# A change to a kernel

A Trainium2 kernel in raw Bass. Each change is traced through the code before it is run; then its result is given, and at the end why.

## The inputs

From the reference program:

~~~python
D_MODEL = 1024
BATCH = 1
SEQ = 512
DEPTH = 1
ATTN_HEADS = 8
HEAD_DIM = 64
ATTN_WIDTH = ATTN_HEADS * HEAD_DIM
MOBA_BLOCK = 256
MOBA_TOPK = 3
MOBA_QCHUNK = 128
REL_BUCKETS = 32
REL_MAX_DISTANCE = 2048
GMLP_WIDTH = D_MODEL // 2
GMLP_GROUPS = 8
GMLP_GROUP_DIM = GMLP_WIDTH // GMLP_GROUPS
GMLP_CHUNK = 128
PEER_HEADS = 8
PEER_NKEYS = 128
PEER_EXPERTS = PEER_NKEYS * PEER_NKEYS
PEER_QDIM = 128
PEER_HALF = PEER_QDIM // 2
PEER_TOPK = 16
PEER_TOKCHUNK = 128
IN_WIDTH = 3 * ATTN_WIDTH + 2 * GMLP_WIDTH + 2 * D_MODEL
NORM_EPS = 1e-6
NEG_INF = -1e30
kernel_name = "hybrid_moba_gmlp_peer_block"
_drawn_inputs = setup_inputs
def setup_inputs(seed: int = 0) -> dict:
    key = jax.random.key(seed)
    ks = jax.random.split(key, 24)
    f32 = jnp.float32
    L = DEPTH
    def nrm(k, shape, scale):
        return jax.random.normal(k, shape, f32) * scale
    return {
        "x": nrm(ks[0], (BATCH, SEQ, D_MODEL), 1.0),
        "c": nrm(ks[1], (BATCH, D_MODEL), 1.0),
        "ada_w": nrm(ks[2], (L, D_MODEL, 6 * D_MODEL), 0.5 * D_MODEL ** -0.5),
        "ada_b": nrm(ks[3], (L, 6 * D_MODEL), 0.02),
        "pre_g1": 1.0 + nrm(ks[4], (L, D_MODEL), 0.02),
        "post_g1": 1.0 + nrm(ks[5], (L, D_MODEL), 0.02),
        "w_in": nrm(ks[6], (L, D_MODEL, IN_WIDTH), D_MODEL ** -0.5),
        "gmlp_ln_g": 1.0 + nrm(ks[7], (L, GMLP_WIDTH), 0.02),
        "gmlp_ln_b": nrm(ks[8], (L, GMLP_WIDTH), 0.02),
        "gmlp_w_s": nrm(ks[9], (L, GMLP_GROUPS, GMLP_CHUNK, GMLP_CHUNK), GMLP_CHUNK ** -0.5),
        "gmlp_b_s": 1.0 + nrm(ks[10], (L, GMLP_GROUPS, GMLP_CHUNK), 0.02),
        "rel_bias": nrm(ks[11], (REL_BUCKETS, ATTN_HEADS), 0.5),
        "w_branch_attn": nrm(ks[12], (L, ATTN_WIDTH, D_MODEL), ATTN_WIDTH ** -0.5),
        "w_branch_gmlp": nrm(ks[13], (L, GMLP_WIDTH, D_MODEL), GMLP_WIDTH ** -0.5),
        "w_out": nrm(ks[14], (L, D_MODEL, D_MODEL), D_MODEL ** -0.5),
        "pre_g2": 1.0 + nrm(ks[15], (L, D_MODEL), 0.02),
        "post_g2": 1.0 + nrm(ks[16], (L, D_MODEL), 0.02),
        "peer_w_query": nrm(ks[17], (L, D_MODEL, PEER_HEADS * PEER_QDIM), D_MODEL ** -0.5),
        "peer_sub_keys": nrm(ks[18], (L, 2, PEER_NKEYS, PEER_HALF), PEER_HALF ** -0.5),
        "peer_u": nrm(ks[19], (L, PEER_EXPERTS, D_MODEL), D_MODEL ** -0.5),
        "peer_v": nrm(ks[20], (L, PEER_EXPERTS, D_MODEL), D_MODEL ** -0.5),
    }
def setup_inputs(seed=0):
    import zlib
    import numpy as np
    out = dict(_drawn_inputs(seed))
    spreads = {}
    factors = {'gmlp_ln_g': 3.466, 'gmlp_ln_b': 3.648, 'gmlp_b_s': 2.87, 'post_g2': 8.0}
    for name, (base, spread) in spreads.items():
        noise = np.random.default_rng([zlib.crc32(name.encode()), seed]).standard_normal(out[name].shape)
        drawn = base * np.exp(spread * noise) if base else spread * noise
        out[name] = jnp.asarray(drawn.astype(out[name].dtype))
    for name, factor in factors.items():
        out[name] = (out[name] * factor).astype(out[name].dtype)
    return out
~~~

## The kernel

This version passes the check below. Parts that the changes do not touch are left out, as marked.

~~~python
from contextlib import ExitStack
import math
import numpy as np
import concourse.bass as bass
from concourse import mybir
P = 128
D = 1024
S = 512
NT = S // P
KD = D // P
HALF = 512
H, DH = 8, 64
# ... lines 13 to 16 left out
PH, NK, QD = 8, 128, 128
TOPK = 16
# ... lines 19 to 23 left out
U32 = mybir.dt.uint32
# ... lines 25 to 32 left out
SLOT = {block: (n + 1) % 2 for n, block in enumerate(BLOCKS[:N_IN])}
# ... lines 34 to 53 left out
GRP, XGRP = 4, 2
EXTRA = (1, 3)
PART = 3
ROWS = GRP + XGRP
DT = NT - 1
EX = P // 2
DS = DT * P - EX
STEP = 4
N_STEP = NK // STEP
RUN, AHEAD_AT = 16, 9
N_RUN = NK // RUN
BEGUN = 2
BEGUN_WITH = {61 + 2 * n: (n // 4, n % 4) for n in range(8)}
def is_ahead(c):
    return c % RUN == AHEAD_AT
def computed(n, c):
    runs, rest = divmod(c, RUN)
    return n * (RUN - 1) + (runs * (RUN - 1) + rest - (rest > AHEAD_AT))
def begun_early(n, c):
    return isinstance(n, int) and n == 0 and c < BEGUN
def split(n, c):
    return computed(n, c) - BEGUN
def turn(n, c):
    return n * (RUN // STEP) + (c // STEP + 1)
def u_turn(n, c):
    runs, rest = divmod(c, RUN)
    fewer = int(rest % STEP == AHEAD_AT % STEP)
    return n * (RUN // STEP - fewer) + (runs * (RUN // STEP - fewer) + rest // STEP + 1 - fewer * (rest > AHEAD_AT))
# ... lines 82 to 87 stand in the diff
    n = np.arange(2 * S) - (P - 1)
    exact = BUCKETS // 2
    nf = np.maximum(n, exact).astype(np.float32)
    large = exact + (np.log(nf / np.float32(exact)) / np.float32(math.log(MAX_DIST / exact))
                     * np.float32(BUCKETS - exact)).astype(np.int32)
    b = np.where(n < exact, n, np.minimum(large, BUCKETS - 1))
    hot = (np.arange(BUCKETS)[:, None] == b[None, :]) & (n >= 0)[None, :]
    return np.concatenate([hot, (n < 0)[None, :]]).astype(np.float32)
def beside(m):
    return fillers(4 + 3 * m, 7 + 3 * m)
def heads_of_bank(t):
    return 2 if t == 0 else 4
def in_order(h, i):
    return 8 * (h // 2) + 2 * i + h % 2 + 1
LATE_COLS = [("col", 1), ("col", 3)]
def begun(pairs):
    return [job for p in pairs if jobs_of(p)[1] for job in jobs_of(p)[0]]
JOBS, PLACES, _used = {}, {}, [0] * 8
def place(jobs, some):
    for n, job in enumerate(jobs):
        JOBS.setdefault(job, len(JOBS))
        b = some[n % len(some)]
        PLACES[job] = (b, _used[b])
        _used[b] += 1
# ... lines 112 to 136 left out
_rest = [("mT", t, f) for t in range(2) for f in range(2)] + [("y", 0, f) for f in range(2)] \
    + [("mT", t, f) for t in range(2, NT) for f in range(2)] + [("y", 1, f) for f in range(2)] \
    + [("h2T", 0, f) for f in range(2)] + [("pq", 0, 0), ("pq", 0, 1), ("sc", 0, 0), ("pq", 0, 2), ("sc", 0, 1)] \
    + [("pq", 0, 3), ("sc", 0, 2)] + [("h2T", 1, f) for f in range(2)] + [("sc", 0, 3)] \
    + [("pq", 1, f) for f in range(2)] + [("sc", 1, q) for q in range(4)] \
    + [("y", t, f) for t in range(2, NT) for f in range(2)] \
    + [("kT", 0)] + [("h2T", 2, f) for f in range(2)] + [("pq", 2, f) for f in range(2)] + [("h2T", 3, f) for f in range(2)]
place(_rest, HIGH + LOW)
BESIDE = [("sc", 2, q) for q in range(4)] + [("pq", 3, f) for f in range(2)] \
    + [("sc", 3, q) for q in range(4)] + [("kT", t) for t in range(1, DT)]
# ... lines 147 to 155 left out
def build(nc, x, c, ada_w, ada_b, rows_g, w_in, ln_gb, w_s, b_s, rel, w_branch, w_out, w_query, keys,
  u_exp, u_by_key, v_exp, hot, ident_in, anti_in, out):
    bias_dram = nc.dram_tensor("bias_scratch", [H, 2 * S], F32, kind="Internal").ap()
    ctx = ExitStack()
    with ctx:
# ... lines 161 to 192 left out
        kT = at("kT", 143.5, [P, NT, S])
# ... lines 194 to 198 left out
        ya_raw, yg_raw = kT, zu
# ... lines 200 to 211 left out
        h2T = at("h2T", 119.5, [P, KD, S])
# ... lines 213 to 215 left out
        top_i = at("top_i", 172, [P, 2 * PH, TOPK], U32)
# ... lines 217 to 229 left out
        def places_of(t):
            m = early if t == 0 else late
            return m[:, 0:384].bitcast(U32).rearrange("p (n h k) -> p n h k", n=3, h=PH), \
                m[:, 1024:1280].rearrange("p (n k) -> p n k", n=2 * PH)
        def digits_of(t):
            m = early if t == 0 else late
            words = m[:, 0:1024].bitcast(U32).rearrange("p (n k) -> p n k", n=4)
# ... lines 237 to 239 left out
        h2_hi = at("h2_hi", split_at, [P, KD, DS], F32R)
        h2_lo = at("h2_lo", split_at + 10, [P, KD, DS], F32R)
        picksT = at("picksT", 178.5, [P, 3, DS])
        h2x = at("h2x", 203.5, [P, D])
        idx_by = at("idx_by", 182.25, [P, NK // GRP, ROWS], U32)
# ... lines 245 to 251 left out
        hot2 = [at(f"hot2_{r}", kb, [P, 4, P]) for r, kb in enumerate((24, 26, 171.5, 32))]
# ... lines 253 to 257 left out
        w_row = at("w_row", 131.5, [P, STEP, DS])
# ... lines 259 to 262 left out
        gel = at("gel", 169.5, [P, 2, DS])
        gated = at("gated", 172.5, [P, 2, DS])
        g_both = at("g_both", 177, [P, 2, DS, 2], F32R)
# ... lines 266 to 269 left out
        a_out = [at(f"a_out{s}", 28 + 1.25 * s, [P, DS]) for s in range(3)]
        a_early = at("a_early", 32.5, [P, DS])
        h2T_kept = at("h2T_kept", 0, [P, KD, DS])
        gel_begun = [at(f"gel_begun{c}", 12 + 1.25 * c, [P, DS]) for c in range(BEGUN)]
# ... lines 274 to 279 left out
        idx_u, idx_v = tiny[:, 0:ROWS].bitcast(U32), tiny[:, ROWS:2 * ROWS].bitcast(U32)
# ... lines 281 to 317 left out
        def stored(eng, *jobs):
            for b, n in last_of(jobs).items():
                eng.wait_ge(bank_free[b], n)
        def multiplied(eng, *jobs):
            for b, n in last_of(jobs).items():
                eng.wait_ge(bank_full[b], n)
        def group(kind):
            return [j for j in JOBS if j[0] == kind]
# ... lines 326 to 343 left out
        merged, x_new, h2_ready, idx_ready = (sem(n) for n in ("merged", "x_new", "h2_ready", "idx_ready"))
        wq_in, expd_ready, h2_hi_done, h2_lo_done, picks_ready, hot1_act, hot2_pool, hots_dve, apart_done = (
            sem(n) for n in ("wq_in", "expd_ready", "h2_hi_done", "h2_lo_done", "picks_ready", "hot1_act",
# ... lines 347 to 359 left out
        h2x_in, ex_ready, ex_in, ex_placed = (sem(n) for n in ("h2x_in", "ex_ready", "ex_in", "ex_placed"))
# ... lines 361 to 372 left out
        DS_GROUPS = P // 4
        ALL_GROUPS = DS // 4
        v_rows_by = v_exp.rearrange("(i b) d -> b i d", b=NK)
        class Blocks:
            def __init__(self, array, axis):
                self.array, self.axis = array, axis
            def __getitem__(self, b):
                at_b = slice(b, b + 1) if isinstance(b, int) else bass.ds(b, 1)
# ... lines 381 to 385 left out
        a_dram = nc.dram_tensor("a_scratch", [N_RUN, P, DS], F32, kind="Internal").ap()
# ... lines 387 to 389 left out
        def pair_done(eng, p):
            jobs, _, last = jobs_of(p)
            if last:
                multiplied(eng, jobs[-1])
# ... lines 394 to 412 left out
        def _(sp):
# ... lines 414 to 463 left out
            multiplied(sp, *group("pv"))
            for t in range(NT):
                sp.dma_start(xr[:, t, :], x[0, t * P:(t + 1) * P, :]).then_inc(x_in[t], 16)
            multiplied(sp, *group("ba"), *group("bg"))
# ... lines 468 to 484 left out
            def load_gates(q, b):
                sp.dma_start(w_row[:, q, 0:DS - EX].rearrange("p (t n) -> p t n", t=SPLIT), w_rows[b]).then_inc(w_row_in[q], 16)
            def store_gates(t):
                sp.wait_ge(w_staged, DS_GROUPS * (t + 1))
# ... lines 489 to 502 left out
            sp.dma_start(h2T_kept, h2T[:, :, 0:DS]).then_inc(x_saved, 16)
            sp.wait_ge(scores_read, NT)
            for half in range(2):
                sp.dma_start(h2x[half * EX:(half + 1) * EX], h2[SPLIT][EX:P]).then_inc(h2x_in, 16)
            sp.wait_ge(picks_ready, SPLIT + 1)
            sp.wait_ge(ex_ready, 1)
            for half in range(2):
                rows, cut = slice(half * EX, (half + 1) * EX), slice(half * EX, (half + 1) * EX)
                sp.dma_start(ex_picks[rows, 0], starts[EX:P, cut]).then_inc(ex_in, 16)
                sp.dma_start(ex_picks[rows, 1], picks[SPLIT][EX:P, 2, cut]).then_inc(ex_in, 16)
# ... lines 513 to 517 left out
            sp.wait_ge(w_staged, DS_GROUPS * 2)
# ... lines 519 to 535 left out
            with sp.Fori(0, N_RUN - 1) as n:
# ... lines 537 to 552 left out
        def _(pool):
# ... lines 554 to 566 left out
            stored(pool, ("ext", 0), ("ext", 1))
            pool.dma_start(bias_dram, ext).then_inc(bias_out, 16)
            pool.wait_ge(bias_out, 16)
            multiplied(pool, *group("xT"))
# ... lines 571 to 581 left out
            multiplied(pool, *group("ba"))
# ... lines 583 to 585 left out
            pool.memset(one, 1.0).then_inc(pool_const, 1)
            link(pool.iota(lane_i, pattern=[[1, P]], base=0, channel_multiplier=0))
            pool.tensor_copy(lane, lane_i).then_inc(pool_const, 1)
            for k, t in NORMS[2 * NT:3 * NT]:
                norm(k, t)
            def gather(n, part, table, rows, ix, ix_set, landed):
                slots = slice(part * PART, (part + 1) * PART)
                at_n = slice(n, n + 1) if isinstance(n, int) else bass.ds(n, 1)
                pool.tensor_copy(ix[:, slots], idx_by[:, at_n, slots].rearrange("p o s -> p (o s)")).then_inc(ix_set[part], 1)
                pool.wait_ge(ix_set[part], n + 1)
                pool.nop().then_inc(pool_passed, 1)
                for s in range(part * PART, (part + 1) * PART):
                    pool.indirect_dma_start(out=rows[s], out_offset=None, in_=table,
                                            in_offset=bass.IndirectOffsetOnAxis(ap=ix[:, s:s + 1], axis=0))\
                        .then_inc(landed[part], 16)
            def gather_u(n, part):
                gather(n, part, u_exp, u_rows, idx_u, idx_u_set, u_rows_in)
            def gather_v(n, part):
                gather(n, part, v_exp, v_rows, idx_v, idx_v_set, v_rows_in)
            def gate_rows(n, g, to, token, some):
                slots = 2 if len(some) == 4 else 4
                if not isinstance(g, int) or g >= 2:
                    pool.wait_ge(w_full, g - (slots - 1))
                    pool.nop().then_inc(pool_passed, 1)
                if not isinstance(n, int) or n:
                    pool.wait_ge(hot2_pool, n)
                    pool.nop().then_inc(pool_passed, 1)
                if isinstance(token, int):
                    four = picksT[:, 1:3, token:token + 4]
                else:
                    pool.tensor_copy(four_picks, picksT[:, 1:3, bass.ds(token, 4)]).then_inc(picks_copied, 1)
                    pool.wait_ge(picks_copied, n + (1 - EARLY))
                    pool.nop().then_inc(pool_passed, 1)
                    four = four_picks
                for j in some:
                    ins = pool.tensor_scalar(to[:, j], lane, four[:, 0, j:j + 1], four[:, 1, j:j + 1],
                                             ALU.is_equal, ALU.mult)
                ins.then_inc(hot2_pool, 1)
            pool.wait_ge(pool_const, 2)
            stored(pool, ("kT", 0))
# ... lines 626 to 636 stand in the diff
            for part in range(2):
                gather_u(0, part)
            pool.wait_ge(x_saved, 16 * NT)
            pool.wait_ge(a_early_full, N_RUN)
            pool.wait_ge(a_full, BEGUN)
            gather_v(0, 0)
            pool.wait_ge(gated_done, BEGUN)
            gather_v(0, 1)
            def next_rows(n):
                for part in range(2):
                    pool.wait_ge(u_rows_used[part], n + 1)
                    pool.nop().then_inc(pool_passed, 1)
                    gather_u(n + 1, part)
                for part in range(2):
                    pool.wait_ge(v_rows_used[part], n + 1)
                    pool.nop().then_inc(pool_passed, 1)
                    gather_v(n + 1, part)
            with pool.Fori(0, N_STEP - 1) as n:
                next_rows(n)
            pool.wait_ge(y_squared, 1)
            link(pool.tensor_scalar(y_sq[:, 2 * DT:2 * DT + 1], y_sq[:, 2 * DT:2 * DT + 1], 1.0, D * EPS,
                                    ALU.mult, ALU.add))
            pool.tensor_tensor(y_rstd[:, DT:DT + 1], y_sq[:, 2 * DT:2 * DT + 1], mhalf, ALU.pow).then_inc(y_normed, 1)
            for t in range(DT):
# ... lines 661 to 665 left out
        def _(pe):
# ... lines 667 to 704 left out
            def pair(p, some=range(4)):
# ... lines 706 to 708 left out
                hi, lo = w_hi[hi_slot(p)], ring_lo[:, SLOT[block], 2 * q:2 * q + 2]
# ... lines 710 to 718 left out
                for j, job in enumerate(jobs):
# ... lines 720 to 723 left out
                    for c in range(2):
                        high, low = rows[c]
                        if block[0] == "in" and block[1] < 2:
                            terms = [(hi[:, c, cut], high), (hi[:, c, cut], low), (lo[:, c, cut], high)]
                        else:
                            terms = [(high[:, cut], hi[:, c]), (high[:, cut], lo[:, c]), (low[:, cut], hi[:, c])]
# ... lines 730 to 736 left out
            def logits(m, some):
                for i in some:
                    w = P * (i + 1)
                    o = [start("s", 2 * m + e, i) for e in range(2)]
                    for e in range(2):
                        rows = slice(DH * e, DH * e + DH)
                        full(pe.matmul(o[e][:, 0:w], qT[rows, m, i * P:(i + 1) * P], kT[rows, m, 0:w],
# ... lines 744 to 770 left out
            stored(pe, *[("in", b, j) for b in range(3) for j in range(4)])
# ... lines 772 to 782 left out
            def values(m):
                stored(pe, *[("pT", 2 * m + e, i) for e in range(2) for i in range(NT)])
# ... lines 785 to 820 left out
            def mixer_out(t):
                stored(pe, ("mT", t, 0), ("mT", t, 1))
# ... lines 823 to 831 left out
            stored(pe, ("mT", 1, 0), ("mT", 1, 1))
# ... lines 833 to 836 left out
            def h2_across(t):
                pe.wait_ge(h2_ready, t + 1)
                for f in range(2):
                    transposes(("h2T", t, f), [h2[t][:, (4 * f + k) * P:(4 * f + k + 1) * P] for k in range(4)])
            def query(t, n):
                f, j = divmod(n, heads_of_bank(t))
                o = start("pq", t, f) if j == 0 else bank("pq", t, f)
                for k in range(KD):
                    last = pe.matmul(o[:, j * P:(j + 1) * P], wq[:, n // 4, k, n % 4 * P:(n % 4 + 1) * P],
                                     h2T[:, k, t * P:(t + 1) * P], start=(k == 0), stop=(k == KD - 1))
                if j == heads_of_bank(t) - 1:
                    full(last, "pq", t, f)
            def match_keys(t, some=range(4)):
                for f in sorted({2 * q // heads_of_bank(t) for q in some}):
                    stored(pe, ("pq", t, f))
# ... lines 852 to 857 left out
            def picks_across(t):
                pe.wait_ge(picks_ready, t + 1)
                transposes(("kT", t), [picks[t][:, a, :] for a in range(3)])
            def across(t):
                h2_across(t)
                stored(pe, ("h2T", t, 0), ("h2T", t, 1))
            h2_across(0)
            mixer_part(1, 1, range(2, KD))
            stored(pe, ("h2T", 0, 0), ("h2T", 0, 1))
# ... lines 867 to 874 left out
            stored(pe, ("h2T", 1, 0), ("h2T", 1, 1))
# ... lines 876 to 880 left out
            picks_across(0)
# ... lines 882 to 885 left out
            stored(pe, *[j for j in JOBS if j not in BESIDE and JOBS[j] >= JOBS["h2T", 3, 1] - 7])
            def spread(g, place, ones, gates):
                if isinstance(g, int):
# ... lines 889 to 891 left out
                    pe.wait_ge(w_staged, g - 1)
                for j in range(4):
                    last = pe.matmul(banks[6 + place % 2][:, j * P:(j + 1) * P], ones[:, j], gates[:, j],
                                     start=True, stop=True)
                last.then_inc(w_full, 1)
            def first_ahead(k, part):
                o = banks[4 + k % 2][:, 0:DS]
                if part == 0:
                    pe.wait_ge(*early_landed(k))
                    if k >= 2:
                        pe.wait_ge(a_copied, k - 1)
                for d in (2 * part, 2 * part + 1):
                    last = pe.matmul(o, u_early[k % 4][:, d], h2T[:, d, 0:DS], start=(d == 0), stop=(d == KD - 1))
                if part == 3:
                    last.then_inc(a_early_full, 1)
            for g in range(EARLY):
                pe.wait_ge(hot1_act, g + 1)
                pe.wait_ge(hot2_pool, g + 1)
                spread(g, g, first_hot1[g % 2], first_hot2[g % 2])
                if g < len(WITH_GROUP):
                    step, t, n = WITH_GROUP[g]
                    if step == "query":
                        query(t, n)
                    else:
# ... lines 916 to 925 stand in the diff
                    pe.wait_ge(x_saved, 16 * (NT + 1))
                    pe.wait_ge(u_raw_in[c], 16)
                    pe.wait_ge(a_copied, N_RUN)
                for d in (2 * part, 2 * part + 1):
                    last = pe.matmul(o, u_raw[:, c, d], h2T_kept[:, d], start=(d == 0), stop=(d == KD - 1))
                if part == 3:
                    last.then_inc(a_full, 1)
            def four_groups(m):
                for q in range(4):
                    pe.wait_ge(hots_dve, m * 4 + (q - (EARLY - 1)))
                    if q % 2 == 1:
                        pe.wait_ge(hot2_pool, m * 2 + (EARLY // 2 + q // 2 + 1))
                    if q == 3:
                        pe.wait_ge(hot1_act, m + (EARLY - EARLY // 4 + 1))
                    spread(m * 4 + q, q, hot1[q], hot2[q])
# ... lines 941 to 947 stand in the diff
            def first(n, c):
                if is_ahead(c):
                    return
                j, r = n * RUN + c, c % 2
                pe.wait_ge(u_lo_done, split(n, c + 1))
                if not isinstance(j, int) or j >= 2:
                    pe.wait_ge(gel_done, j - 1)
                o = banks[6 + r][:, 0:DS]
                for k in range(KD):
                    pe.matmul(o, u_hi[:, r, k], h2_hi[:, k], start=(k == 0), stop=False)
                    pe.matmul(o, u_hi[:, r, k], h2_lo[:, k], start=False, stop=False)
                    last = pe.matmul(o, u_lo[:, r, k], h2_hi[:, k], start=False, stop=(k == KD - 1))
                last.then_inc(a_full, 1)
            def second(n, c):
                j, r = n * RUN + c, c % 2
                pe.wait_ge(v_lo_done, j + 1)
                pe.wait_ge(g_lo_done, j + 1)
                is_first, is_last = (isinstance(j, int) and j == n for n in (0, NK - 1))
                both = g_both[:, r, DS - EX:DS].rearrange("p t a -> p (t a)")
                for f in range(2):
                    o, half = banks[2 * (DT - 1) + f][:, :], slice(f * HALF, (f + 1) * HALF)
                    pe.matmul(o, both, v_hi[:, r, half], start=is_first, stop=False)
                    last = pe.matmul(o, both, v_lo[:, r, half], start=False, stop=is_last)
                if is_last:
                    last.then_inc(y_full, 1)
                for t in range(DT - 1):
                    hi, lo = (g_both[:, r, t * P:(t + 1) * P, a] for a in range(2))
                    for f in range(2):
                        o, half = banks[2 * t + f][:, :], slice(f * HALF, (f + 1) * HALF)
                        pe.matmul(o, hi, v_hi[:, r, half], start=is_first, stop=False)
                        pe.matmul(o, hi, v_lo[:, r, half], start=False, stop=False)
                        last = pe.matmul(o, lo, v_hi[:, r, half], start=False, stop=is_last)
# ... lines 980 to 983 left out
            pe.wait_ge(w_staged, ALL_GROUPS)
            pe.wait_ge(h2_lo_done, 1)
# ... lines 986 to 990 left out
            with pe.Fori(1, N_RUN - 1) as n:
# ... lines 992 to 1007 left out
        def _(act):
# ... lines 1009 to 1021 left out
            for f in range(2):
                o = take(act, "ext", f)
                act.activation(ext[:, f * HALF:(f + 1) * HALF], o[0:H, :], ACT.Copy).then_inc(free("ext", f), 1)
            for t in range(NT):
                act.wait_ge(rstd_ready, t + 1)
                act.activation(nat[:, t, :], xr[:, t, :], ACT.Copy, scale=rstd(0, t)).then_inc(xn_ready, 1)
            for t in range(NT):
                for f in range(2):
                    o = take(act, "xT", t, f)
                    act.activation(quads(xnT, t, f), four(o), ACT.Copy).then_inc(free("xT", t, f), 1)
            def high(p):
# ... lines 1033 to 1036 left out
                act.activation(w_hi[hi_slot(p)], ring[:, SLOT[block], 2 * q:2 * q + 2], ACT.Copy).then_inc(w_hi_done, 1)
            def rows_high(q):
                act.wait_ge(h_scaled, q + 1)
                act.activation(hT_hi[:, 2 * q:2 * q + 2], xnT[:, 2 * q:2 * q + 2], ACT.Copy).then_inc(h_hi_done, 1)
            def out_of_banks(b):
                for j in range(4):
                    o = take(act, "in", b, j)
                    done = free("in", b, j)
                    if b == 0:
                        act.activation(qT[:, j, :], o[:, :], ACT.Copy, scale=DH ** -0.5).then_inc(done, 1)
                    elif b < 3:
                        act.activation((kT, va)[b - 1][:, j, :], o[:, :], ACT.Copy).then_inc(done, 1)
# ... lines 1049 to 1086 left out
            multiplied(act, *group("gT"))
            for t in range(NT):
                act.activation(yg_raw[:, :, t * P:(t + 1) * P], four(bank("gT", t)), ACT.Copy)\
                    .then_inc(free("gT", t), 1)
            def probs_across(h):
                if h >= 2:
                    multiplied(act, ("pv", h - 2))
                for i in range(NT):
                    o = take(act, "pT", h, i)
                    w = P * (i + 1)
                    act.activation(pT[:, h % 2, 0:i + 1, i * P:(i + 1) * P],
                                   o[:, 0:w].rearrange("p (j q) -> p j q", j=i + 1), ACT.Copy)\
                        .then_inc(free("pT", h, i), 1)
            for m in range(H // 2):
# ... lines 1101 to 1111 left out
                for h in (2 * m, 2 * m + 1):
                    rows = slice(DH * (h % 2), DH * (h % 2) + DH)
                    o = take(act, "pv", h)
                    act.activation(ya_raw[rows, m, :], o[rows, :], ACT.Copy).then_inc(free("pv", h), 1)
# ... lines 1116 to 1118 left out
                stored(act, ("pv", 2 * m), ("pv", 2 * m + 1))
                act.activation(ya_hi[:, m], ya_raw[:, m], ACT.Copy).then_inc(ya_hi_done, 1)
# ... lines 1121 to 1123 left out
                if m < 2:
                    half = slice(2 * m, 2 * m + 2)
                    stored(act, *group("gT"))
                    act.activation(yg_hi[:, half], yg_raw[:, half], ACT.Copy).then_inc(yg_hi_done, 1)
            for p in range(38, 44):
                high(p)
            def merged_across(t):
                for f in range(2):
                    o = take(act, "mT", t, f)
                    act.activation(quads(mT, t, f), four(o), ACT.Copy, scale=0.5).then_inc(free("mT", t, f), 1)
            multiplied(act, ("pv", H - 1))
            merged_across(0)
            merged_across(1)
            def mixer_half(t, f):
                o = take(act, "y", t, f)
                act.activation(nat[:, t, f * HALF:(f + 1) * HALF], o[:, :], ACT.Copy).then_inc(free("y", t, f), 1)
            def mixer_out(t):
                mixer_half(t, 0)
                mixer_half(t, 1)
                stored(act, ("y", t, 0), ("y", t, 1))
# ... lines 1144 to 1155 left out
            multiplied(act, *group("ba"), *group("bg"))
# ... lines 1157 to 1162 left out
            def h2_across(t):
                for f in range(2):
                    o = take(act, "h2T", t, f)
                    act.activation(quads(h2T, t, f), four(o), ACT.Copy).then_inc(free("h2T", t, f), 1)
            def query(t, f):
                if t and f == 0:
                    multiplied(act, *[("sc", t - 1, q) for q in range(4)])
                o, w = take(act, "pq", t, f), heads_of_bank(t)
                act.activation(pqT[:, w * f:w * f + w, :], o[:, 0:w * P].rearrange("p (k t) -> p k t", k=w), ACT.Copy)\
                    .then_inc(free("pq", t, f), 1)
            def match_keys(t, some=range(4)):
# ... lines 1174 to 1177 left out
                for q in some:
                    o = take(act, "sc", t, q)
                    act.activation(scores[:, t % 2, 2 * q:2 * q + 2, :], o[:, :].rearrange("p (e k) -> p e k", e=2),
                                   ACT.Copy).then_inc(free("sc", t, q), 1)
            def picks_across(t):
                o = take(act, "kT", t)
                n = min(P, DS - t * P)
                act.activation(picksT[:, :, t * P:t * P + n],
                               o[:, 0:3 * P].rearrange("p (a t) -> p a t", a=3)[:, :, 0:n], ACT.Copy)\
                    .then_inc(free("kT", t), 1)
            h2_across(0)
            mixer_half(1, 1)
            stored(act, ("y", 1, 0), ("y", 1, 1))
# ... lines 1191 to 1209 left out
            picks_across(0)
# ... lines 1211 to 1213 left out
            def stage(g, r, t, at_token):
                act.wait_ge(w_full, g + 1)
                o = banks[6 + r][:, :].rearrange("p (t b) -> p b t", t=4)
                tokens = slice(at_token, at_token + 4) if isinstance(at_token, int) else bass.ds(at_token, 4)
                act.activation(staged[t][:, :, tokens], o, ACT.Copy).then_inc(w_staged, 1)
            def late_hots(m, t):
                n = m + (EARLY - EARLY // 4 + t * DS_GROUPS // 4 + 1)
# ... lines 1221 to 1226 left out
            def stages(t, lo, hi):
                with act.Fori(lo, hi) as m:
                    for r in range(4):
                        stage(m * 4 + (t * DS_GROUPS + r), r % 2, t, m * 16 + 4 * r)
# ... lines 1231 to 1244 left out
            act.wait_ge(h2_ready, NT)
            act.wait_ge(sq_ready, sq[0])
            multiplied(act, *group("y"))
            act.wait_ge(pool_const, 2)
            stored(act, ("kT", 0))
            first_hots(0)
            first_hots(1)
            query(2, 1)
            h2_across(3)
            for g in range(EARLY):
                stage(g, g % 2, 0, 4 * g)
                if g in AHEAD_OUT:
                    k = AHEAD_OUT[g]
                    act.wait_ge(a_early_full, k + 1)
                    if k >= 3:
                        act.wait_ge(a_saved, 16 * (k - 2))
                    act.activation(a_out[k % 3], banks[4 + k % 2][:, 0:DS], ACT.Copy).then_inc(a_copied, 1)
                if g + 2 < EARLY:
                    first_hots(g + 2)
                step, t, n = WITH_GROUP[g] if g < len(WITH_GROUP) else (None, 0, 0)
                if step == "query" and n in (3, 7):
                    query(t, n // 4)
                elif step == "match":
# ... lines 1268 to 1286 stand in the diff
                if is_ahead(c):
                    return
                j, q, r = n * RUN + c, c % STEP, c % 2
                act.wait_ge(u_raw_in[q], 16 * u_turn(n, c))
                if not isinstance(j, int) or j > BEGUN:
                    act.wait_ge(a_full, computed(n, c - 1))
                act.activation(u_hi[:, r], u_raw[:, q], ACT.Copy).then_inc(u_hi_done, 1)
            def gelu_begun(c):
                act.wait_ge(a_full, c + 1)
                act.activation(gel_begun[c], banks[4 + c][:, 0:DS], ACT.Gelu_apprx_tanh).then_inc(gel_done, 1)
            stages(2, 0, 2)
            act.wait_ge(w_upper_stored, 16)
            u_high(0, BEGUN)
            stages(2, 2, 3)
            gelu_begun(0)
            stages(2, 3, (ALL_GROUPS - 2 * DS_GROUPS) // 4)
            def v_high(n, c):
                j, q, r = n * RUN + c, c % STEP, c % 2
                act.wait_ge(v_raw_in[q], 16 * turn(n, c))
                if not isinstance(j, int) or j >= 2:
                    act.wait_ge(v_done, j - 1)
                act.activation(v_hi[:, r], v_raw[:, q], ACT.Copy).then_inc(v_hi_done, 1)
            def half_gates(n, c):
                j, q = n * RUN + c, c % STEP
                at_j = slice(j, j + 1) if isinstance(j, int) else bass.ds(j, 1)
                act.activation(w_row[:, q, DS - EX:DS], staged[SPLIT][:, at_j].rearrange("p o t -> p (o t)"), ACT.Copy)
            def block_step(n, c):
                b, r = n * RUN + c, c % 2
                if not begun_early(n, c):
# ... lines 1316 to 1319 left out
                    if not isinstance(b, int) or b >= 2:
                        act.wait_ge(gated_done, b - 1)
                    act.activation(gel[:, r], a_early if is_ahead(c) else banks[6 + r][:, 0:DS], ACT.Gelu_apprx_tanh)\
                        .then_inc(gel_done, 1)
                if not isinstance(b, int) or 0 < b and b + 2 < NK:
                    u_high(n, c + 2)
                act.wait_ge(gated_done, b + 1)
                if not isinstance(b, int) or b >= 2:
                    act.wait_ge(v_done, b - 1)
                act.activation(g_both[:, r, :, 0], gated[:, r], ACT.Copy).then_inc(g_hi_done, 1)
                if not isinstance(b, int) or b + 1 < NK:
# ... lines 1331 to 1336 left out
            act.wait_ge(w_staged, ALL_GROUPS)
# ... lines 1338 to 1340 left out
            def run(n):
                for c in range(RUN):
                    block_step(n, c)
                    first_rows = isinstance(n, int) and n == 0 and c < STEP
# ... lines 1345 to 1347 left out
            with act.Fori(1, N_RUN - 1) as n:
# ... lines 1349 to 1354 left out
            for f in range(2):
                act.activation(y_parts[:, f * HALF:(f + 1) * HALF], banks[2 * (DT - 1) + f][:, :], ACT.Copy)\
# ... lines 1357 to 1367 left out
        def _(dve):
# ... lines 1369 to 1382 left out
            stored(dve, ("colT",))
# ... lines 1384 to 1387 left out
            def with_gain(row):
                n, one, by = {2: (0, 0.0, ALU.add), 4: (1, 1.0, ALU.add), 5: (2, math.sqrt(D), ALU.mult)}[row]
                stored(dve, ("ada", 2 * row), ("ada", 2 * row + 1))
                dve.wait_ge(gains_in, 16)
                dve.scalar_tensor_tensor(mod(row), mod(row), one, gains[:, n], by, ALU.mult).then_inc(mods_ready, 1)
            def chunks(b):
                n = ADA_ORDER.index(b)
                s = sums[:, n % 2]
                if n >= 2:
                    a = ADA_ORDER[n - 2]
                    multiplied(dve, ("col", a) if a < ADA_COLS else ("ada", a))
# ... lines 1399 to 1420 left out
            def rows_low(q):
# ... lines 1422 to 1424 left out
                dve.tensor_tensor(hT_lo[:, two], xnT[:, two], hT_hi[:, two].bitcast(F32), ALU.subtract)\
                    .then_inc(h_lo_done, 1)
            def low(p):
# ... lines 1428 to 1430 left out
                dve.tensor_tensor(ring_lo[:, SLOT[block], two], ring[:, SLOT[block], two],
                                  w_hi[hi_slot(p)].bitcast(F32), ALU.subtract).then_inc(w_lo_done, 1)
            def zv_spread(t):
                stored(dve, ("in", 4, t))
                link(dve.bn_stats(bn(t), zv[:, t, :]))
                dve.bn_aggr(mv(t), bn(t)).then_inc(v_var, 1)
            def zv_normed(t):
                dve.wait_ge(v_rs, t + 1)
                link(dve.tensor_scalar(zv[:, t, :], zv[:, t, :], mv(t)[:, 0:1], v_rstd(t), ALU.subtract, ALU.mult))
# ... lines 1440 to 1445 left out
            stored(dve, *group("xT"))
# ... lines 1447 to 1487 left out
            stored(dve, *[("in", 3, t) for t in range(NT)])
# ... lines 1489 to 1498 left out
            def biased(m, some=range(NT)):
                if m and 0 in some:
                    multiplied(dve, *[("pT", 2 * m - 2 + e, i) for e in range(2) for i in range(NT)])
# ... lines 1502 to 1521 left out
            for m in range(H // 2):
# ... lines 1523 to 1530 left out
                dve.tensor_tensor(ya_lo[:, m], ya_raw[:, m], ya_hi[:, m].bitcast(F32), ALU.subtract).then_inc(ya_lo_done, 1)
# ... lines 1532 to 1534 left out
                if m < 2:
                    half = slice(2 * m, 2 * m + 2)
                    dve.wait_ge(yg_hi_done, m + 1)
                    dve.tensor_tensor(yg_lo[:, half], yg_raw[:, half], yg_hi[:, half].bitcast(F32), ALU.subtract)\
                        .then_inc(yg_lo_done, 1)
            stored(dve, *group("in"))
# ... lines 1541 to 1546 left out
            def merge(f):
                cut = slice(f * HALF, (f + 1) * HALF)
                for t in range(NT):
# ... lines 1550 to 1552 left out
                    stored(dve, ("ba", t, f), ("bg", t, f))
# ... lines 1554 to 1579 left out
            def settled():
                dve.wait_ge(dve_tick, ticks[0])
            def pick(t):
                side = [scores[:, t % 2, n // 2, (n % 2) * NK:(n % 2 + 1) * NK] for n in range(2 * PH)]
                place, top_f = places_of(t)
                for some in ([range(4 * q, 4 * q + 4) for q in range(4)] if t == 0 else [range(2 * PH)]):
                    stored(dve, *[("sc", t, q) for q in range(some[0] // 4, some[-1] // 4 + 1)])
# ... lines 1587 to 1589 left out
                    settled()
# ... lines 1591 to 1598 left out
                    settled()
# ... lines 1600 to 1606 left out
                    settled()
                for i0, i1, nj in ((0, CORNER, TOPK), (CORNER, TOPK, CORNER)):
                    lo, n = (0, CORNER * TOPK) if i0 == 0 else (CORNER * TOPK, CANDS - CORNER * TOPK)
                    shape = [P, PH, i1 - i0, nj]
                    by_side = top.rearrange("p (h a) k -> p h a k", a=2)
                    ins = dve.tensor_tensor(
                        cands[:, :, lo:lo + n].rearrange("p h (i j) -> p h i j", j=nj),
# ... lines 1614 to 1621 left out
                settled()
# ... lines 1623 to 1627 left out
                settled()
# ... lines 1629 to 1632 left out
                settled()
# ... lines 1634 to 1636 left out
                settled()
                if t >= 2:
                    dve.wait_ge(expd_ready, t - 1)
                tick(dve.tensor_tensor(shifted[:, t % 2].rearrange("p (h k) -> p h k", h=PH), best,
                                       best[:, :, 0:1].to_broadcast([P, PH, TOPK]), ALU.subtract))
# ... lines 1642 to 1644 left out
                settled()
# ... lines 1646 to 1649 left out
                settled()
# ... lines 1651 to 1654 left out
                settled()
                tick(dve.tensor_scalar(first, i_of, float(CORNER), float(CORNER * (TOPK - CORNER)),
                                       ALU.mult, ALU.add))
                settled()
                tick(dve.scalar_tensor_tensor(first, i_of, float(TOPK), first, ALU.mult, ALU.min))
                settled()
                tick(dve.tensor_tensor(j_of, place[:, 0], first, ALU.subtract))
                settled()
                for n in range(4):
                    tick(dve.tensor_scalar(ones_of[n], as_number, 3 - n, 1, ALU.logical_shift_right, ALU.bitwise_and))
                settled()
                wide, halves = [P, PH, TOPK, TOPK // 2], halves_of(t)
                for half in range(2):
# ... lines 1668 to 1671 left out
                    settled()
                    tick(dve.copy_predicated(to, at_half.rearrange("p (n k) -> p n k", n=PH).unsqueeze(3).to_broadcast(wide),
                                             top_f[:, sides, TOPK // 2:TOPK].unsqueeze(2).to_broadcast(wide)))
                settled()
                for n, width in ((1, 4), (2, 2), (3, 1)):
                    where = ones_of[n].rearrange("p (a k) -> p a k", a=2).unsqueeze(3).to_broadcast([P, 2, P, width])
                    tick(dve.copy_predicated(halves[:, :, :, 0:width], where, halves[:, :, :, width:2 * width]))
                    settled()
# ... lines 1680 to 1684 left out
                settled()
            def divide(t):
                dve.wait_ge(expd_ready, t + 1)
                heads = expd[t].rearrange("p (h k) -> p h k", h=PH)
                tick(dve.tensor_reduce(esum, heads, AX, ALU.add))
                settled()
                tick(dve.reciprocal(einv, esum))
                settled()
                dve.tensor_tensor(picks[t][:, 2, :].rearrange("p (h k) -> p h k", h=PH), heads,
                                  einv.unsqueeze(2).to_broadcast([P, PH, TOPK]), ALU.mult).then_inc(picks_ready, 1)
            x_step(0)
            multiplied(dve, *group("mT"))
            h2_step(0)
            x_step(1)
            dve.wait_ge(h2_ready, 1)
            pick(0)
            divide(0)
            multiplied(dve, *[("h2T", t, f) for t in range(2) for f in range(2)])
            pick(1)
            pick(2)
            divide(1)
            pick(3)
            divide(2)
            tick(dve.scalar_tensor_tensor(starts.bitcast(U32), picks[SPLIT][:, 0, :], float(NK), picks[SPLIT][:, 1, :],
# ... lines 1709 to 1727 stand in the diff
                    return
                q, r = c % STEP, c % 2
                dve.wait_ge(u_hi_done, split(n, c + 1))
                dve.tensor_tensor(u_lo[:, r], u_raw[:, q], u_hi[:, r].bitcast(F32), ALU.subtract)\
                    .then_inc(u_lo_done, 1)
            def four_groups(m):
                for r in range(4):
                    dve.wait_ge(w_full, m * 4 + (r - 3))
                    if r < 3:
                        dve.tensor_tensor(hot1[r], lane.unsqueeze(1).to_broadcast([P, 4, P]),
                                          picksT[:, 0, bass.ds(m * 16 + 4 * r, 4)].unsqueeze(2).to_broadcast([P, 4, P]),
                                          ALU.is_equal)
                    for j in range(4 - POOL_ROWS[r]):
                        token = bass.ds(m * 16 + (4 * r + j), 1)
# ... lines 1742 to 1748 stand in the diff
                four_groups(m)
            divide(3)
            dve.wait_ge(a_saved, 16 * N_RUN)
            dve.wait_ge(hot1_act, EARLY + (ALL_GROUPS - EARLY) // 4)
            link(dve.memset(acc0, 0.0))
            dve.wait_ge(picks_ready, NT)
            for to, of in mine:
                ins = dve.tensor_copy(gate_by[:, :, to], by_four[2][:, :, of])
            ins.then_inc(ex_placed, 1)
            dve.tensor_copy(gate_by[:, :, 1:4:2], by_two[1]).then_inc(ex_placed, 1)
            def v_low(n, c):
                j, q, r = n * RUN + c, c % STEP, c % 2
                dve.wait_ge(v_hi_done, j + 1)
                dve.tensor_tensor(v_lo[:, r], v_raw[:, q], v_hi[:, r].bitcast(F32), ALU.subtract)\
                    .then_inc(v_lo_done, 1)
            def block_step(n, c):
                b, q, r = n * RUN + c, c % STEP, c % 2
                dve.wait_ge(gel_done, BEGUN if begun_early(n, c) else b + 1)
                dve.wait_ge(w_row_in[q], 16 * turn(n, c))
                dve.tensor_tensor(gated[:, r], gel_begun[c] if begun_early(n, c) else gel[:, r], w_row[:, q], ALU.mult)\
                    .then_inc(gated_done, 1)
                if not isinstance(b, int) or 0 < b and b + 2 < NK:
                    u_low(n, c + 2)
                dve.wait_ge(g_hi_done, b + 1)
                dve.tensor_tensor(g_both[:, r, :, 1], gated[:, r], g_both[:, r, :, 0].bitcast(F32), ALU.subtract)\
                    .then_inc(g_lo_done, 1)
            def next_values(n, c):
                b = n * RUN + c
                if not isinstance(b, int) or b + 1 < NK:
                    v_low(n, c + 1)
            def own(n, q):
# ... lines 1780 to 1789 left out
                after_first = not isinstance(n, int) or n > 0
                if q == 2:
# ... lines 1792 to 1794 left out
                    at_n = slice(n, n + 1) if isinstance(n, int) else bass.ds(n, 1)
# ... lines 1796 to 1816 left out
            dve.wait_ge(h2x_in, 32)
            dve.wait_ge(ex_placed, 2)
            dve.wait_ge(w_full, ALL_GROUPS)
# ... lines 1820 to 1841 left out
            with dve.Fori(1, N_RUN - 1) as n:
# ... lines 1843 to 1886 left out
~~~

## The check

Each version is built for the chip and then run in the instruction-level simulator with its race detector on. The run must end, and the outputs must be finite and agree with the reference within bounds. A version can fail by a data race, a semaphore race, a deadlock, NaN or inf, wrong values, a read of memory that it has not written, or a refusal by the build. The simulator fills memory that was never written with NaN and refuses most reads of bytes that still belong to an earlier tile.

## Change 1, to the kernel above

~~~diff
--- before.py
+++ after.py
@@ -82,6 +82,7 @@
 CORNER = 4
 CANDS = CORNER * TOPK + (TOPK - CORNER) * CORNER
 EARLY = 28
+PICKS_WITH = 24
 OWN, SPLIT = NT - 1, NT - 2
 POOL_ROWS = (0, 2, 0, 1)
 def bucket_onehot():
@@ -626,11 +627,15 @@
             pool.wait_ge(h2_ready, NT)
             for g in range(EARLY):
                 gate_rows(g, g, first_hot2[g % 2], 4 * g, range(4))
-            stored(pool, ("kT", 1), ("kT", 2))
-            with pool.Fori(EARLY // 4, ALL_GROUPS // 4) as m:
-                for n in range(2):
-                    gate_rows(m * 2 + (EARLY // 2 + n), m * 4 + (2 * n + 1), hot2[2 * n + 1], m * 16 + (8 * n + 4),
-                              range(4 - POOL_ROWS[2 * n + 1], 4))
+            stored(pool, ("kT", 1))
+            def late_rows(lo, hi):
+                with pool.Fori(lo, hi) as m:
+                    for n in range(2):
+                        gate_rows(m * 2 + (EARLY // 2 + n), m * 4 + (2 * n + 1), hot2[2 * n + 1], m * 16 + (8 * n + 4),
+                                  range(4 - POOL_ROWS[2 * n + 1], 4))
+            late_rows(EARLY // 4, DS_GROUPS // 4)
+            stored(pool, ("kT", 2))
+            late_rows(DS_GROUPS // 4, ALL_GROUPS // 4)
             multiplied(pool, *group("h2T"))
             pool.wait_ge(idx_ready, 1)
             pool.wait_ge(w_stored[1], 16)
@@ -916,10 +921,10 @@
                         match_keys(t)
                 for k, part in AHEAD_WITH.get(g, []):
                     first_ahead(k, part)
+                if g == PICKS_WITH:
+                    picks_across(1)
             pe.wait_ge(w_staged, EARLY)
-            picks_across(1)
-            picks_across(2)
-            stored(pe, ("kT", 1), ("kT", 2))
+            stored(pe, ("kT", 1))
             def first_begun(c, part):
                 o = banks[4 + c][:, 0:DS]
                 if part == 0:
@@ -941,7 +946,11 @@
                     if isinstance(m, int) and m * 4 + q in BEGUN_WITH:
                         first_begun(*BEGUN_WITH[m * 4 + q])
             alone = min(BEGUN_WITH) // 4
-            with pe.Fori(EARLY // 4, alone) as m:
+            with pe.Fori(EARLY // 4, DS_GROUPS // 4) as m:
+                four_groups(m)
+            picks_across(2)
+            stored(pe, ("kT", 2))
+            with pe.Fori(DS_GROUPS // 4, alone) as m:
                 four_groups(m)
             for m in range(alone, ALL_GROUPS // 4):
                 four_groups(m)
@@ -1268,19 +1277,21 @@
                     match_keys(t)
                 if g == 14:
                     gates_exp(1)
-                if g == 26:
+                if g == 22:
                     gates_exp(2)
-            act.wait_ge(h2x_in, 32)
-            act.activation(h2_hi, h2T[:, :, 0:DS], ACT.Copy).then_inc(h2_hi_done, 1)
+                if g == PICKS_WITH:
+                    picks_across(1)
+                if g == EARLY - 3:
+                    act.wait_ge(h2x_in, 32)
+                    act.activation(h2_hi, h2T[:, :, 0:DS], ACT.Copy).then_inc(h2_hi_done, 1)
             gates_exp(3)
-            picks_across(1)
-            picks_across(2)
             act.wait_ge(a_saved, 16 * N_RUN)
             stages(0, EARLY // 4, DS_GROUPS // 4)
+            picks_across(2)
             act.wait_ge(h2_lo_done, 1)
             act.wait_ge(x_saved, 16 * (NT + 1))
             act.wait_ge(ex_in, 64)
-            multiplied(act, ("kT", 1), *group("pq"))
+            multiplied(act, ("kT", 2), *group("pq"))
             stages(1, 0, DS_GROUPS // 4)
             act.wait_ge(w_stored[0], 16)
             def u_high(n, c):
@@ -1709,19 +1720,14 @@
                                           ALU.mult, ALU.add))
             settled()
             dve.nop().then_inc(ex_ready, 1)
-            dve.wait_ge(h2_hi_done, 1)
-            dve.tensor_tensor(h2_lo, h2T[:, :, 0:DS], h2_hi.bitcast(F32), ALU.subtract).then_inc(h2_lo_done, 1)
             by_four = [picks[OWN][:, a].rearrange("p (n s) -> p n s", s=GRP) for a in range(3)]
             mine = (slice(0, 3, 2), slice(0, 2)), (slice(4, 6), slice(2, 4))
             for to, of in mine:
                 ins = dve.scalar_tensor_tensor(idx_by[:, :, to], by_four[0][:, :, of], float(NK), by_four[1][:, :, of],
                                                ALU.mult, ALU.add)
             tick(ins)
-            settled()
-            dve.wait_ge(ex_in, 64)
             by_two = [ex_picks[:, a].rearrange("p (n s) -> p n s", s=XGRP) for a in range(2)]
-            dve.tensor_copy(idx_by[:, :, 1:4:2], by_two[0].bitcast(U32)).then_inc(idx_ready, 1)
-            stored(dve, ("kT", 1), ("kT", 2))
+            stored(dve, ("kT", 0), ("kT", 1))
             dve.wait_ge(pool_const, 2)
             def u_low(n, c):
                 if is_ahead(c):
@@ -1742,7 +1748,15 @@
                         ins = dve.tensor_scalar(hot2[r][:, j], lane, picksT[:, 1, token], picksT[:, 2, token],
                                                 ALU.is_equal, ALU.mult)
                     ins.then_inc(hots_dve, 1)
-            with dve.Fori(EARLY // 4, ALL_GROUPS // 4 - 1) as m:
+            with dve.Fori(EARLY // 4, DS_GROUPS // 4) as m:
+                four_groups(m)
+            dve.wait_ge(h2_hi_done, 1)
+            dve.tensor_tensor(h2_lo, h2T[:, :, 0:DS], h2_hi.bitcast(F32), ALU.subtract).then_inc(h2_lo_done, 1)
+            settled()
+            dve.wait_ge(ex_in, 64)
+            dve.tensor_copy(idx_by[:, :, 1:4:2], by_two[0].bitcast(U32)).then_inc(idx_ready, 1)
+            stored(dve, ("kT", 2))
+            with dve.Fori(DS_GROUPS // 4, ALL_GROUPS // 4 - 1) as m:
                 four_groups(m)
             u_low(0, BEGUN)
             with dve.Fori(ALL_GROUPS // 4 - 1, ALL_GROUPS // 4) as m:
~~~

### Trace

1. Hunks in order.
 - Adds the constant `PICKS_WITH = 24`.
 - Pool: waits only on `("kT", 1)`, runs `late_rows(7, 8)`, waits on `("kT", 2)`, then runs `late_rows(8, 20)`. Touches `hot2[1]`, `hot2[3]`, `hot2_pool`, `picks_copied`.
 - PE: `picks_across(1)` moves to g = 24. Its later loop is split at m = 8, with `picks_across(2)` and `stored(pe, ("kT", 2))` between. Touches the kT banks and banks 6/7.
 - ACT: `gates_exp(2)` moves from 26 to 22, `picks_across(1)` to g = 24, `h2_hi` to g = 25. `picks_across(2)` moves after `stages(0, 7, 8)`, and the later wait names `("kT", 2)`.
 - DVE: `h2_lo`, the `ex_in` wait, the extra `idx_by` columns and the kT 2 wait move after `four_groups(7)`.

2. Sizes. DS = 3*128 - 64 = 320, DS_GROUPS = 32, ALL_GROUPS = 80, EARLY = 28. The loops become m = 7, then m = 8..19 (on DVE 8..18, with 19 still separate). m = 7 uses tokens 112..127, which kT 0 supplies. m = 8..15 uses 128..255 (kT 1), and m = 16..19 uses 256..319 (kT 2). Is any token read before its transpose? DVE waits for kT 0 and 1 before m = 7 and kT 2 before m = 8. Pool already has `stored(pool, ("kT", 0))`, then kT 1, then kT 2 before m = 8. Each slice is covered by a direct wait.

3. ACT reads `picksT` itself in the late hots, whose body is partly left out. For t = 1 the tokens are 128..255. ACT wrote them at g = 24, PE waits on `stored(pe, ("kT", 1))` before group 28, and ACT waits on `w_full` 29 in `stages(0, 7, 8)`. For tokens from 256, PE waits on `stored(pe, ("kT", 2))` before group 32, and ACT sees `w_full` 33 and more in `stages(1, ...)`. The self-written bytes are ordered through PE in both cases, even if late hots run one m ahead inside `stages(1, ...)`. At m = 7 such a lookahead would touch only kT 1, whose transpose precedes it; the exact read line is left out.

4. Counts at m = 7. Pool n = 0: `gate_rows(28, 29, ...)` waits for `w_full` 26, `hot2_pool` 28 and `picks_copied` 28 + (1 - 28) = 1. n = 1: g = 31, waits 28, 29 and 2. PE: `hots_dve` 1, 2, 3, 4, `hot2_pool` 29 and 30, and `hot1_act` 7 + 22 = 29. `late_hots` computes n = 7 + 22 = 29 for t = 0. At m = 8: Pool waits on `hot2_pool` 30 and `picks_copied` 3; PE on `hots_dve` 5. At m = 19: PE waits on `hots_dve` 49..52 and `hot2_pool` 53, 54. Splitting the loops changes none of these absolute values.

5. Can g = 24 deadlock? PE `picks_across(1)` needs `picks_ready` 2. DVE makes it in `divide(1)`, after `pick(2)`, with `gates_exp(1)` at g = 14. `pick(2)` needs the `sc 2` banks. The content of `WITH_GROUP` is left out; the work visible for it is four matches of t = 2, eight queries and four matches of t = 3, at most 16 steps, which ends before 24. ACT at 24 has already staged and posted `first_hots(26)` before it waits for the transpose. PE at 24 needs only `w_staged` 23 for its spread. No cycle is visible.

6. `gates_exp(2)` at g = 22 needs what `pick(2)` shifts, and `pick(2)` waits only for `expd_ready` 1. `pick(3)` waits for 2, given at g = 14. `divide(2)` then gets `expd_ready` 3 earlier than before. The chain runs forward.

7. ACT at g = 25 waits `h2x_in` 32. SP issues those loads after `scores_read` 4, which `pick(3)` gives. Can PE be stuck behind ACT? ACT has staged 26 groups and posted hot1 for g = 27, so PE's `w_staged` wait of 26 at g = 27 passes. PE's own `hot1_act` and `hot2_pool` waits also pass, and `first_ahead(7)` needs `a_copied` 6. So `EARLY - 3` is the point where PE can finish all early spreads while ACT waits. A cycle would need SP to wait, ahead of `h2x`, for an `a_out` copy made at g = 25 after the wait or at g = 26, 27. SP lines 489 to 502 are left out, and no printed line shows such a wait.

8. Memory for the earlier `h2_hi` (10 KiB at `split_at`, value left out). The old point came after `w_full` 28; the new one after `w_full` 26. A conflict needs `h2_hi` to overlay the early hot tiles or `u_early`. `scores` are covered by `h2x_in`, which follows `scores_read`, and the old code relied on that same edge. `h2x` at 203.5 and `idx_by` ending at 183 leave 20.5 KiB between, where the 20 KiB pair fits; that is consistent but not printed.

9. PSUM. Could kT 1 during g = 24 collide with spread banks 6/7 or `first_ahead` banks 4/5? kT 1 and kT 2 belong to `BESIDE`, together with `sc 3` and `pq 3`, which already run in this loop, and the PE's wait before it excludes `BESIDE` jobs. `take` waits for the transpose before ACT reads, and `start` guards reuse. Within its bank kT 1 follows `sc 3` in `JOBS`, matching the new issue order. The placement line itself is left out.

10. DVE waits that moved. `four_groups(7)` now runs before `ex_in` 64, so it writes `hot2[0]` (24), `hot2[1]` (26) and `hot2[2]` (171.5 to 173.5 KiB) while SP may still read `starts` and `picks[SPLIT]`. `top_i` at 172 is read by DVE only in finished picks. Addresses of `starts`, `picks` and `hot1` are left out, so no overlap is shown. Pool's m = 7 rows go to `hot2[1]` and `hot2[3]` (26 and 32 KiB), possibly during `pick(3)`, because kT 2 no longer holds Pool. The printed pick buffers near 172 and above are elsewhere.

11. `h2_lo` and `idx_by`. DVE waits `h2_hi_done` 1 before reading `h2_hi`. `settled()` still covers `tick(ins)`, as no tick occurs in the loop. `idx_ready` comes before Pool needs it, and Pool waits after all late rows. ACT's `h2_lo_done` wait follows its `picks_across(2)`, and DVE posts `h2_lo_done` before waiting on kT 2. DVE's m = 7 needs only `w_full` up to 28. PE's `picks_across(2)` needs `picks_ready` 3 from `divide(2)`, done earlier. ACT reaches `picks_across(2)` after groups 28..31, which PE sends before the transpose. The three engines do not wait in a ring.

12. Arithmetic is unchanged, and operands are the old ones in the old memories, so engine legality is unchanged. The riskiest access is the earlier `h2_hi` write at g = 25, closed by `act.wait_ge(h2x_in, 32)` as far as printed lines show. Next is the m = 7 hot rows without `ex_in`. No certain fault was found, and the residual risk is an unseen overlap or an SP wait. The forecast is a pass.

Verdict before the run: it passes the check (chance of passing: 71 in 100).

### Result

The version deadlocked.

~~~text
DeadlockException: Deadlock detected!
simulate(): machine quiescent with 5 timeline(s) still parked — deadlock:
  Core 0: PL waits for an instruction of its own.
  The program has branches, so an instruction said to be still to come may never run.
  Core 0: PL is stuck at I-1141 (EventSemaphore, just before kernel.py:622): picks_copied (Sem189) is 1 and must be >= 3. PL I-1129 (TensorCopy, kernel.py:617) adds 1 on each pass of its loop, and PL is stuck in that loop at I-1141; 1 more instruction would add to it.
  Core 0: SP is stuck at I-367 (DMACopy, kernel.py:520): w_staged (Sem188) is 33 and must be >= 64. ACT I-7018 (Activation, kernel.py:1227) adds 1 on each pass of its loop, and ACT is stuck in that loop at I-10958; 15 more instructions would add to it.
  Core 0: PE is stuck at I-3799 (EventSemaphore, just before kernel.py:899): hot2_pool (Sem184) is 30 and must be >= 31. PL I-1143 (TensorScalarPtr, kernel.py:622) would add 1, but comes 2 instructions after I-1141, where PL is stuck; 1 more instruction would add to it.
  Core 0: ACT is stuck at I-10958 (FusedRegOps, just before kernel.py:1227): w_full (Sem187) is 33 and must be >= 34. PE I-3790 (Matmult, kernel.py:899) adds 1 on each pass of its loop, and PE is stuck in that loop at I-3799; 23 more instructions would add to it.
  Core 0: DVE is stuck at I-11002 (FusedRegOps, just before kernel.py:1743): w_full (Sem187) is 33 and must be >= 34. PE I-3790 (Matmult, kernel.py:899) adds 1 on each pass of its loop, and PE is stuck in that loop at I-3799; 23 more instructions would add to it.
~~~

## Trying a fix

PL is stuck in the m = 8 pass: n = 30 needs `picks_copied` 30 + (1 - 28) = 3 and finds 1. `hot2_pool` is 30, so 28 early rows and both m = 7 rows ran, yet m = 7 copied nothing. `late_rows(EARLY // 4, DS_GROUPS // 4)` is a one-pass loop; these counts show that its m is a plain integer. `isinstance(token, int)` then chose the direct slice and skipped the copy twice. PE lacks `hot2_pool` 31; ACT and DVE lack `w_full` 34; SP lacks `w_staged` 64. The repair can supply both copies, or lower the later waits by 2. Limiting the direct slice to tokens below 4 * EARLY = 112 keeps the old copies, waits and count. The other printed integer tests that m = 7 reaches count nothing.

~~~diff
--- before.py
+++ after.py
@@ -612,5 +612,5 @@
                     pool.wait_ge(hot2_pool, n)
                     pool.nop().then_inc(pool_passed, 1)
-                if isinstance(token, int):
+                if isinstance(token, int) and token < 4 * EARLY:
                     four = picksT[:, 1:3, token:token + 4]
                 else:
~~~

Early tokens end at 108; m = 7 uses 116 and 124, so it copies twice with waits 1 and 2, and m = 8 meets 3. Reuse of `four_picks` stays behind `hot2_pool`. `bass.ds` with an integer is already built by DVE's one-pass loops. No count or space total is new. What remains is a fault after group 33 that the deadlock hid, such as a race from the moved waits or a left-out SP order; this keeps the chance below certainty. Chance of passing: 85 in 100.

The patched version passed the check.

The run confirms that two copies were missing and that the rest of the change passes the check with them; the patched version was not run on a chip. The patch cures the fault: the m = 7 calls copy again, and each wait keeps its old count. It adds no order that the first kernel lacked and gives up neither an overlap nor a part of the change. One sentence above needs a correction: the tests on `g` and `n` in `gate_rows` do guard increments, of `pool_passed`. At m = 7, `g` is at least 2 and `n` is not zero, so an integer takes the same branch there as a loop index, and those counts do not change.

## Why change 1 failed

A wait computed from an absolute index holds only if each earlier call that it counts makes its increment. Here the Python type of `token` chose the branch with the increment, while the wait went by `n + (1 - EARLY)`. The passing run bears out that a one-trip `Fori` gives a plain int: otherwise the added test would alter nothing. Before the change, one `Fori(7, 20)` sent every late call through the copy.

By the code's arithmetic the emitted program would also hang a chip (not run): Pool waits for an increment that only its own later instructions could make.

The trace in hindsight. Step 4 is where it went wrong. It gave the `picks_copied` waits as 1 and 2 at m = 7 and 3 at m = 8, then said "Splitting the loops changes none of these absolute values." The waits were counted and the increments were not. It assumed that m = 7 takes the copying branch.

The split creates a loop of exactly one trip, so both branches of `if isinstance(token, int):` needed a count. `four_groups` on PE also asks `isinstance(m, int)`, a sign that such helpers are called with both types.

Step 12's claim that the operands are the old ones falls with it: in the failing version the two m = 7 calls on Pool read `picksT` directly instead of `four_picks`. The patched version restores the old operand.

The remaining wait values in step 4 recount correctly. Step 5 says that PE at g = 24 needs only `w_staged` 23 for its spread; the loop also waits for `hot1_act` 25 and `hot2_pool` 25. The run got past that point. Step 10's list of what DVE writes to the `hot2` tiles at m = 7 is short by `hot2[3]` (32 KiB): with `POOL_ROWS[3]` = 1, DVE writes three of its four rows. That played no part in the deadlock.

To carry over. When a change turns a loop index into a plain integer, as a split that leaves a piece with a single trip does here, recount every semaphore whose increment or wait sits behind an `isinstance(..., int)` test. Set the increments actually made in both branches against waits computed from the absolute index.
